# A change to a kernel

A Trainium2 kernel in Tile. Each change is traced through the code before it is run; then its result is given, and at the end why.

## The inputs

From the reference program:

~~~python
D_MODEL = 1024
BATCH = 1
SEQ = 512
DEPTH = 2
N_MIXERS = 2
N_RWKV_LAYERS = (DEPTH + 1) // 2
N_DSA_LAYERS = DEPTH // 2
N_META = 16
D_FF = 2816
NORM_EPS = 1e-6
HEAD_DIM = 64
ROPE_DIM = HEAD_DIM // 4
ROPE_THETA = 500000.0
RWKV_HEADS = D_MODEL // HEAD_DIM
D_DECAY_LORA = 64
D_AAA_LORA = 64
D_GATE_LORA = 160
RWKV_LN_EPS = 64e-5
ATT_HEADS = D_MODEL // HEAD_DIM
ATT_KV_HEADS = 4
ATT_GROUP = ATT_HEADS // ATT_KV_HEADS
IDX_HEADS = 8
IDX_DIM = 64
TOPK_MAX = 256
Q_BLOCK = 128
ATT_Q_W = ATT_HEADS * HEAD_DIM
ATT_KV_W = ATT_KV_HEADS * HEAD_DIM
IDX_Q_W = IDX_HEADS * IDX_DIM
ATT_SPLITS = (ATT_Q_W, ATT_Q_W + ATT_KV_W, ATT_Q_W + 2 * ATT_KV_W,
              ATT_Q_W + 2 * ATT_KV_W + IDX_Q_W, ATT_Q_W + 2 * ATT_KV_W + IDX_Q_W + IDX_DIM)
ATT_IN_W = ATT_Q_W + 2 * ATT_KV_W + IDX_Q_W + IDX_DIM + IDX_HEADS
kernel_name = "hybrid_rwkv7_dsa_macaron"
_drawn_inputs = setup_inputs
def setup_inputs(seed: int = 0) -> dict:
    key = jax.random.key(seed)
    ks = jax.random.split(key, 32)
    f32 = jnp.float32
    def nrm(k, shape, scale):
        return jax.random.normal(k, shape, f32) * scale
    D = D_MODEL
    A = N_RWKV_LAYERS
    S = N_DSA_LAYERS
    return {
        "x": nrm(ks[0], (BATCH, SEQ, D), 1.0),
        "meta": nrm(ks[1], (N_META, D), 1.0),
        "norm_g": 1.0 + nrm(ks[2], (DEPTH, 3, D), 0.02),
        "ffn_w_in": nrm(ks[3], (DEPTH, 2, D, 2 * D_FF), D ** -0.5),
        "ffn_w_out": nrm(ks[4], (DEPTH, 2, D_FF, D), D_FF ** -0.5),
        "rk_mix": jax.random.uniform(ks[5], (A, 6, D), f32),
        "rk_w_r": nrm(ks[6], (A, D, D), D ** -0.5),
        "rk_w_k": nrm(ks[7], (A, D, D), D ** -0.5),
        "rk_w_v": nrm(ks[8], (A, D, D), D ** -0.5),
        "rk_w_o": nrm(ks[9], (A, D, D), D ** -0.5),
        "rk_w0": -0.6 + nrm(ks[10], (A, D), 0.3),
        "rk_w1": nrm(ks[11], (A, D, D_DECAY_LORA), D ** -0.5),
        "rk_w2": nrm(ks[12], (A, D_DECAY_LORA, D), 0.1 * D_DECAY_LORA ** -0.5),
        "rk_a0": nrm(ks[13], (A, D), 0.1),
        "rk_a1": nrm(ks[14], (A, D, D_AAA_LORA), D ** -0.5),
        "rk_a2": nrm(ks[15], (A, D_AAA_LORA, D), 0.1 * D_AAA_LORA ** -0.5),
        "rk_g1": nrm(ks[16], (A, D, D_GATE_LORA), D ** -0.5),
        "rk_g2": nrm(ks[17], (A, D_GATE_LORA, D), D_GATE_LORA ** -0.5),
        "rk_k_k": 0.85 + nrm(ks[18], (A, D), 0.05),
        "rk_k_a": 1.0 + nrm(ks[19], (A, D), 0.05),
        "rk_r_k": nrm(ks[20], (A, RWKV_HEADS, HEAD_DIM), 0.1),
        "rk_lnx_g": 1.0 + nrm(ks[21], (A, D), 0.02),
        "rk_lnx_b": nrm(ks[22], (A, D), 0.02),
        "at_w_in": nrm(ks[23], (S, D, ATT_IN_W), D ** -0.5),
        "at_q_g": 1.0 + nrm(ks[24], (S, HEAD_DIM), 0.02),
        "at_k_g": 1.0 + nrm(ks[25], (S, HEAD_DIM), 0.02),
        "at_w_o": nrm(ks[26], (S, ATT_Q_W, D), ATT_Q_W ** -0.5),
    }
def setup_inputs(seed=0):
    import zlib
    import numpy as np
    out = dict(_drawn_inputs(seed))
    spreads = {}
    factors = {'rk_w1': 5.015,
     'rk_w2': 4.946,
     'rk_k_k': 5.362,
     'rk_lnx_g': 3.678,
     'rk_lnx_b': 3.611,
     'at_q_g': 8.0,
     'at_k_g': 8.0}
    for name, (base, spread) in spreads.items():
        noise = np.random.default_rng([zlib.crc32(name.encode()), seed]).standard_normal(out[name].shape)
        drawn = base * np.exp(spread * noise) if base else spread * noise
        out[name] = __import__('jax').numpy.asarray(drawn.astype(out[name].dtype))
    for name, factor in factors.items():
        out[name] = (out[name] * factor).astype(out[name].dtype)
    return out
~~~

## The kernel

This version passes the check below. Parts that the changes do not touch are left out, as marked.

~~~python
import math
from contextlib import ExitStack
import numpy as np
import concourse.bass as bass
import concourse.tile as tile
from concourse import mybir
from concourse._compat import with_exitstack
F32 = mybir.dt.float32
F32R = mybir.dt.float32r
I32 = mybir.dt.int32
AF = mybir.ActivationFunctionType
OP = mybir.AluOpType
AX = mybir.AxisListType
D = 1024
DT = 8
T = 528
NMETA = 16
FF = 2816
FT = 22
# ... lines 20 to 33 stand in the diff
OKA, HW0, HA0 = 152, 160, 168
# ... lines 35 to 55 stand in the diff
    wa2 = [("wa2", m) for m in range(DT)]
    s = [("d", "wk", d) for d in range(DT)]
    for m in range(3, DT):
        for half in range(2):
            s.append(("m", "wk", m, half))
            s += [lora.pop(0) for _ in range(2) if lora]
    for key, at in (("wv", (2, 6, 11, 12, 13, 14, 15)), ("wr", (1,))):
        for d in range(DT):
            s.append(("d", key, d))
# ... lines 65 to 70 left out
def proj_blocks():
    out = []
    for kind, *a in proj_steps():
# ... lines 74 to 81 left out
        elif kind == "g1":
            out += [blk("g1", a[0], m) for m in range(2)]
    return out
def out_blocks():
    s = [blk("g2", k, m) for m in range(DT) for k in range(2)]
    return s + [blk("wo", d, m) for m in range(DT) for d in range(DT)]
def idx_blocks():
    return [("idx", d, g * 292, (g + 1) * 292) for g in range(2) for d in range(DT)]
def kvq_blocks():
# ... lines 91 to 99 stand in the diff
    units, width = [], 0
    for name, *args in stages:
        for piece in f[name](*args):
            w = piece[3] - piece[2]
            if not units or width + w > 1024:
                units.append([])
                width = 0
            units[-1].append((piece, width))
            width += w
    return units
def unit_width(u):
# ... lines 111 to 136 stand in the diff
        while self.nhi <= min(last, n - 1):
            while self.nraw < min(self.nlo + self.raw_bufs, n):
                self._load(self.nraw)
                self.nraw += 1
            r = self.raw[self.nhi]
            hi = self.pool.tile([128, 1024], F32R, name="whi", bufs=self.bufs)
            self.nc.scalar.activation(hi[:, :r.shape[1]], r, AF.Copy)
            self.hi[self.nhi] = hi
            self.nhi += 1
    def split(self, last):
        while self.nlo <= min(last, len(self.units) - 1):
            self.round(self.nlo)
            r = self.raw.pop(self.nlo)
            w = r.shape[1]
            lo = self.pool.tile([128, 1024], F32R, name="wlo", bufs=self.bufs)
            self.nc.vector.tensor_sub(lo[:, :w], r, self.hi[self.nlo][:, :w].bitcast(F32))
            self.lo[self.nlo] = lo
            self.nlo += 1
    def prefetch(self):
        if self.pos < len(self.flat):
            self.split(self.flat[self.pos][0] + self.ahead)
    def take(self, piece):
# ... lines 159 to 166 stand in the diff
class Lag:
    def __init__(self):
        self.queue = []
    def later(self, ticks, f):
        self.queue.append([ticks, f])
    def tick(self):
        now, keep = [], []
        for e in self.queue:
            e[0] -= 1
            (now if e[0] <= 0 else keep).append(e)
        self.queue = keep
        for _, f in now:
            f()
    def flush(self):
        while self.queue:
            self.tick()
class Split:
    def __init__(self, pool, n, r, name, bufs=1):
        self.t0 = r[0]
        self.hi = pool.tile([128, n, r[1] - r[0]], F32R, name=name + "_hi", bufs=bufs)
        self.lo = pool.tile([128, n, r[1] - r[0]], F32R, name=name + "_lo", bufs=bufs)
    def at(self, k, r):
        s = slice(r[0] - self.t0, r[1] - self.t0)
        return self.hi[:, k, s], self.lo[:, k, s]
# ... lines 191 to 208 left out
    return np.concatenate([np.asarray(c[k], np.float32) for k, _ in CST], 1)
@with_exitstack
def trunk(ctx, tc, wall, units, h0, vec, cstd, gqk, out, stop=None, pace=(1.0, 1.0, 1.0, 1.0, 1.0)):
    nc = tc.nc
    consts = ctx.enter_context(tc.tile_pool(name="consts", bufs=1))
    wpool = ctx.enter_context(tc.tile_pool(name="wpool", bufs=1))
    work = ctx.enter_context(tc.tile_pool(name="work", bufs=2))
    psum = ctx.enter_context(tc.tile_pool(name="psum", bufs=1, space=bass.MemoryType.PSUM))
    dram = ctx.enter_context(tc.tile_pool(name="dram", bufs=1, space=bass.MemoryType.DRAM))
# ... lines 218 to 224 stand in the diff
    nc.gpsimd.dma_start(vecs[:, :152], vec)
    cst = {}
    def load_constants(pool, *keys):
        c0 = 0
        for k, w in CST:
            if k in keys:
                cst[k] = pool.tile([128, w], F32, name=k)
                nc.gpsimd.dma_start(cst[k], cstd[:, c0:c0 + w])
            c0 += w
    load_constants(consts, "ident", "bd", "mask", "reset", "hsel")
    ident, bd, mask = cst["ident"], cst["bd"], cst["mask"]
    nc.vector.tensor_scalar(vecs[:, OKA:OKA + 8], vecs[:, KA:KA + 8], -1.0, 1.0, op0=OP.mult, op1=OP.add)
    nc.vector.tensor_scalar(vecs[:, HW0:HW0 + 16], vecs[:, W0:W0 + 16], 0.5, None, op0=OP.mult)
    ones = consts.tile([128, 128], F32, name="ones")
    nc.vector.memset(ones, 1.0 / D)
    small = consts.tile([128, 4], F32, name="small")
    EHALF = math.exp(-0.5)
    for i, v in enumerate((EHALF / 4, -EHALF / 2, EHALF / 2)):
        nc.vector.memset(small[:, i:i + 1], v)
    qtr, nhalf, phalf = (small[:, i:i + 1] for i in range(3))
    scrL = dram.tile([9, 2, 8, CH, CH], F32, name="scrL")
# ... lines 246 to 258 stand in the diff
        nc.tensor.matmul(p, w[0], x[0], start=first, stop=False)
        nc.tensor.matmul(p, w[0], x[1], start=False, stop=False)
        nc.tensor.matmul(p, w[1], x[0], start=False, stop=last)
    def split(hi, lo, src, gp=False):
        nc.scalar.activation(hi, src, AF.Copy)
        if gp:
            nc.gpsimd.tensor_tensor(lo, src, hi.bitcast(F32), op=OP.subtract)
        else:
            nc.vector.tensor_sub(lo, src, hi.bitcast(F32))
    def newton(y, x, it, a):
        nc.vector.tensor_scalar(it, x.bitcast(I32), 1, None, op0=OP.logical_shift_right)
        nc.vector.tensor_scalar(y.bitcast(I32), it, -1.0, 1597463007.0, op0=OP.mult, op1=OP.add)
        for _ in range(3):
            nc.vector.tensor_mul(a, x, y)
            nc.vector.scalar_tensor_tensor(a, a, -0.5, y, op0=OP.mult, op1=OP.mult)
            nc.vector.scalar_tensor_tensor(y, a, 1.5, y, op0=OP.add, op1=OP.mult)
    class Norm:
        def __init__(self, i):
            self.gcol = NG + 8 * i
            self.ss, self.last, self.rstd = {}, {}, {}
        def add(self, d, r, lag=None):
            n = r[1] - r[0]
# ... lines 281 to 287 stand in the diff
                nc.scalar.activation(t[:, :n], hs, AF.Square)
                if 0 < d < DT - 1:
                    add = lambda: nc.vector.tensor_add(self.ss[r][:, :n], self.ss[r][:, :n], t[:, :n])
                    lag.later(1, add) if lag else add()
            lag.later(1, square) if lag else square()
        def stat(self, r, keep=True):
            if r in self.rstd:
                return
# ... lines 296 to 343 stand in the diff
            nc.scalar.activation(g[:, :n], pg[:, :n], AF.Silu)
# ... lines 345 to 437 stand in the diff
            credit += c * pace
            while bg is not None and credit > 0:
                x = next(bg, "end")
                if x == "end":
                    bg = None
                elif x is None:
                    credit = 0.0
                    break
# ... lines 446 to 451 stand in the diff
                assert x is not None
    def until(g, flag, have):
        while g is not None and flag not in have:
            x = next(g, "end")
            assert x is not None and x != "end"
# ... lines 457 to 466 left out
    def proj(R, norm, sp, core, XB):
        r, n, pad, nch = R.r, R.n, R.pad, R.nch
        hn2 = [core.tile([128, 4, 1 + 288], F32, name="ynat", bufs=2) for _ in range(2)]
        hn = [hn2[d // 4][:, d % 4] for d in range(DT)]
        for i in range(2):
            if pad:
# ... lines 473 to 479 stand in the diff
            x = work.tile([128, 288], F32, name="tb", bufs=4)
            nc.vector.scalar_tensor_tensor(x[:, :n], xx[d // 4][:, d % 4, :n], col(MIX + 8 * i + d),
                                           hn[d][:, 1:1 + n], op0=OP.mult, op1=OP.add)
            hi = sp.tile([128, 288], F32R, name="xm_hi", bufs=XB)
            lo = sp.tile([128, 288], F32R, name="xm_lo", bufs=XB)
            def make():
                split(hi[:, :n], lo[:, :n], x[:, :n], gp=True)
# ... lines 487 to 527 left out
            lf = work.tile([128, 288], F32, name="ta")
# ... lines 529 to 537 left out
            s = work.tile([128, 288], F32, name="ta")[:, :n]
            e = work.tile([128, 288], F32, name="tb", bufs=4)[:, :n]
# ... lines 540 to 565 left out
        ps, dec, pl, pg = {}, {}, None, None
        for kind, *st in proj_steps():
            if kind == "d":
                key, d = st
                if d == 0:
                    ps = {m: bank() for m in range(3)}
# ... lines 572 to 579 left out
            elif kind == "m":
                key, m, half = st
# ... lines 582 to 593 left out
            elif kind == "lora":
                key, d = st
# ... lines 596 to 611 left out
            else:
                d = st[0]
                pg = pg or (bank(), bank())
# ... lines 615 to 624 left out
    def prep(R, core):
        n, nch = R.n, R.nch
        q = 96 if R.pad else 128
        nq = n // q
        expand = core.tile([128, 1024], F32, name="prod")
        nc.sync.dma_start(expand[:16], cstd[:16, CST_EXPAND:])
        def squares(m):
            t = work.tile([128, 288], F32, name="pa" if m % 2 else "pb", bufs=1)[:, :n]
            nc.scalar.activation(chunks(t), R.BKV[:, m, :nch, 1], AF.Square, scale=col(KK + m))
            return t
        pss = bbank()
        pv = pss[:, :nq * 16].rearrange("p (q h) -> p q h", h=16)
# ... lines 637 to 648 stand in the diff
        it = work.tile([128, 3, 16], I32, name="kri", bufs=1)[:q, :nq]
        a2 = work.tile([128, 3, 16], F32, name="kra", bufs=1)[:q, :nq]
        newton(rn, ss, it, a2)
        yield 2500
        prt = bbank()
        for i in range(nq):
            nc.tensor.transpose(prt[:16, i * q:(i + 1) * q], rn[:, i], ident[:q, :q])
        rt = work.tile([128, 288], F32, name="wx", bufs=1)[:16]
# ... lines 657 to 694 left out
        for c0, c1, t0 in parts:
# ... lines 696 to 717 left out
    def scan(R, core, S):
# ... lines 719 to 722 left out
        def tiles():
# ... lines 724 to 735 left out
        nxt = tiles()
# ... lines 737 to 740 left out
        for c in range(R.nch):
            bkn, uv = nxt
            more = c + 1 < R.nch
            ry = bbank("ry")
# ... lines 745 to 756 left out
            if more:
                nxt = tiles()
# ... lines 759 to 776 left out
            s3 = sp_.rearrange("p (m i) -> p m i", i=64)
# ... lines 778 to 837 left out
        for m0 in range(0, DT, 4):
# ... lines 839 to 860 left out
    def outproj(R, sp, nxt):
# ... lines 862 to 867 left out
        for m in range(DT):
# ... lines 869 to 872 left out
            t = work.tile([128, 288], F32, name="ta")
# ... lines 874 to 877 left out
            split(hi[:, :n], lo[:, :n], t[:, :n])
            xs[m] = (hi[:, :n], lo[:, :n])
            yield 2 * 339
        for m in range(DT):
            p = bank()
            for d in range(DT):
                mm3(p[:, :n], W.take(blk("wo", d, m)), xs[d], d == 0, d == DT - 1)
            residual(m, r, p[:, pad:n], 1.0)
# ... lines 886 to 932 stand in the diff
    TOK = [(0, 16), (16, 144), (144, 272), (272, 400), (400, 528)]
    load_constants(at, "causal", "cos", "sin")
    gb = at.tile([128, 2, 64], F32, name="gb")
    nc.gpsimd.dma_start(gb, gqk.rearrange("(o a) b -> o a b", o=1).broadcast_to([128, 2, 64]))
    kT = at.tile([128, 4, T], F32, name="kT")
    V = at.tile([128, 5, 256], F32, name="V")
    kiT = at.tile([128, T], F32, name="kiT")
    qiT = [at.tile([128, 4, 128], F32, name=f"qiT{i}") for i in range(4)]
    wi = at.tile([128, 4, 8], F32, name="wi")
    qT = {}
    have = set()
    def rope(x, nh, k, i):
        xv = x.rearrange("p (h e) -> p h e", e=64)[:k, :, 0:16].rearrange("p h (a e) -> p h a e", e=8)
        cs_, sn = (cst[q][:k, None, 8 * i:8 * i + 8].unsqueeze(1).to_broadcast([k, nh, 2, 8])
                   for q in ("cos", "sin"))
        t = work.tile([128, 288], F32, name="pa", bufs=1)
        tv = t.rearrange("p (q h a e) -> p q h a e", q=2, a=2, e=8)
        tc_, ts = (tv[:k, q, :nh] for q in range(2))
        nc.vector.tensor_tensor(tc_, xv, cs_, op=OP.mult)
# ... lines 952 to 980 stand in the diff
        kc = 512 if i else 0
        rope(q[:, 0:kc + 64], kc // 64 + 1, k, i)
        nc.vector.tensor_copy(q[:k, kc + 64:kc + 128], q[:k, kc:kc + 64])
        yield 2500
        p = bbank()
        nc.tensor.transpose(p[:, :k], q[:k, kc:kc + 128], ident[:k, :k])
        nc.scalar.activation(kiT[:, TOK[i][0]:TOK[i][1]], p[:, :k], AF.Copy)
        if i:
            p = bbank()
            pv = p.rearrange("p (m t) -> p m t", t=128)
            for m in range(4):
                nc.tensor.transpose(pv[:, m], q[:, 128 * m:128 * m + 128], ident)
            nc.scalar.activation(qiT[i - 1], pv, AF.Copy)
        yield 800
# ... lines 995 to 997 left out
    def select(i):
# ... lines 999 to 1016 left out
        for t in range(TOPK // 8):
            src = sc if t == 0 else wk
# ... lines 1019 to 1026 left out
    def qknorm(dst, p, k, nh, which):
# ... lines 1028 to 1030 left out
        ss, rs, tt = (st[:k, j, :nh] for j in range(3))
        sq = at.tile([128, 512], F32, name="qsq", bufs=1)
        v3 = lambda ap: ap.rearrange("p (h e) -> p h e", e=64)
        nc.scalar.activation(sq[:k, :w_], p, AF.Square)
        nc.vector.tensor_reduce(ss, v3(sq[:k, :w_]), axis=AX.X, op=OP.add)
        nc.vector.tensor_scalar(ss, ss, 1.0 / 64, EPS, op0=OP.mult, op1=OP.add)
        newton(rs, ss, it, tt)
        nc.vector.tensor_tensor(v3(dst), v3(p), rs.unsqueeze(2).to_broadcast([k, nh, 64]), op=OP.mult)
        nc.vector.tensor_tensor(v3(dst), v3(dst), gb[:k, which:which + 1].to_broadcast([k, nh, 64]), op=OP.mult)
    todo = []
    def flush():
        for f in todo:
# ... lines 1043 to 1059 stand in the diff
            nc.scalar.activation(qT[i][:, 4 * (g - 1):4 * g], pv, AF.Copy)
            if g == 2:
                have.add(("q", i))
        for g in range(3):
            tl = [i for i in toks if i or g == 0]
            ps = {i: bank() for i in tl}
            for d in range(DT):
# ... lines 1067 to 1073 stand in the diff
                yield 650 * len(tl)
# ... lines 1075 to 1086 stand in the diff
                    qknorm(x, ps[i], k, 8, 0)
                    rope(x, 8, k, i)
                    todo.append(lambda i=i, g=g, x=x: heads_q(i, g, x))
                yield 1000
    def attend(i, XO):
# ... lines 1092 to 1094 left out
        on = at.tile([128, 16, 64], F32, name="on", bufs=1)
        sm = at.tile([128, 2, 8], F32, name="sm", bufs=1)
        pr, pt, po = {}, {}, {}
        def logits(hh):
# ... lines 1099 to 1102 left out
            for j, (s0, s1) in enumerate(sg):
                p = bbank()
                nc.tensor.matmul(p[:, :s1 - s0], qT[i][half, c], kT[half, g, s0:s1], start=True, stop=True)
                nc.vector.tensor_tensor_reduce(out=lg[:, s0:s1], in0=p[:, :s1 - s0], in1=b[:, s0:s1],
                                               scale=1.0, scalar=-3e38, op0=OP.add, op1=OP.max,
# ... lines 1108 to 1164 left out
    def ao(XO, r, nxt):
        for m in range(DT):
            p = bank()
            for d in range(DT):
                mm3(p[:, :256], W.take(blk("ao", d, m)), XO.at(d, r), d == 0, d == DT - 1)
            residual(m, r, p[:, :256], 1.0)
            nxt.add(m, r)
            yield 8 * 339
    def chain(*gs):
        for g in gs:
            yield from g
# ... lines 1176 to 1208 stand in the diff
        return a.reshape(-1, DT, 128).transpose(2, 0, 1).reshape(128, -1)
    def pad(a, rows, width, c0=0):
        z = np.zeros((rows, width), np.float32)
        z[:a.shape[0], c0:c0 + a.shape[1]] = a
        return z
    mats = {}
# ... lines 1215 to 1234 left out
def kernel(**inputs):
    import concourse.bacc as bacc
    from concourse.bass_utils import run_bass_kernel_spmd
    arrays, mats = lay_out(inputs)
    units = plan()
# ... lines 1240 to 1248 left out
~~~

## The check

Each version is built for the chip and then run in the instruction-level simulator with its race detector on. The run must end, and the outputs must be finite and agree with the reference within bounds. A version can fail by a data race, a semaphore race, a deadlock, NaN or inf, wrong values, a read of memory that it has not written, or a refusal by the build. The simulator fills memory that was never written with NaN and refuses most reads of bytes that still belong to an earlier tile. Tile gives a tile its slot at its first write; tiles of one tag take their slots in the order in which the code first writes them, while other ready work may be reordered; a deadlock over slots is found when the kernel is built.

## Change 1, to the kernel above

~~~diff
--- before.py
+++ after.py
@@ -20,14 +20,13 @@
 NTOK = 512
 A = (0, 272)
 B = (272, 528)
-AB = (A, B)
 QA = (16, 272)
 QB = (272, 528)
 EPS = 1e-6
 BIG = 1e30
 TOPK = 128
 CH = 32
-GROUPS1 = ((0, 6), (6, 12), (12, 18), (18, 22))
+GROUPS = ((0, 6), (6, 12), (12, 18), (18, 22))
 IDX_W = 584
 KVQ_W = 512
 NG, MIX, W0, A0, KK, KA, RK, LNG, LNB = 0, 48, 96, 104, 112, 120, 128, 136, 144
@@ -35,21 +34,20 @@
 NVEC = 176
 def blk(key, k, m):
     return (key, k, m * 128, (m + 1) * 128)
-def ffn_blocks(l, j, both):
+def ffn_blocks(l, j, groups=(0, 4)):
     win, wout = f"win{l}{j}", f"wout{l}{j}"
-    nhead = 2 if both else 4
     out = []
-    for g, (f0, f1) in enumerate(GROUPS1):
+    for g in range(*groups):
+        f0, f1 = GROUPS[g]
         tiles = []
         for f in range(f0, f1):
             tiles += [f, FT + f]
         if g == 0:
-            out += [blk(win, d, m) for d in range(DT) for m in tiles[:nhead]]
-            tiles = tiles[nhead:]
+            out += [blk(win, d, m) for d in range(DT) for m in tiles[:4]]
+            tiles = tiles[4:]
         out += [blk(win, d, m) for m in tiles for d in range(DT)]
-        pair = 0 if both and g == len(GROUPS1) - 1 else 2
-        out += [blk(wout, f, m) for f in range(f0, f1) for m in range(pair)]
-        out += [blk(wout, f, m) for m in range(pair, DT) for f in range(f0, f1)]
+        out += [blk(wout, f, m) for f in range(f0, f1) for m in range(2)]
+        out += [blk(wout, f, m) for m in range(2, DT) for f in range(f0, f1)]
     return out
 def proj_steps():
     lora = [("lora", key, d) for key in ("lw", "la") for d in range(DT)]
@@ -91,9 +89,9 @@
     return [("kvq", d, g * KVQ_W, (g + 1) * KVQ_W) for g in range(3) for d in range(DT)]
 def ao_blocks():
     return [blk("ao", d, m) for m in range(DT) for d in range(DT)]
-STAGES = (("ffn", 0, 0, False), ("proj",), ("ffn", 0, 0, False), ("out",), ("proj",), ("ffn", 0, 1, False),
-          ("out",), ("ffn", 0, 1, False), ("ffn", 1, 0, True), ("idx",), ("kvq",), ("kvq",),
-          ("ao",), ("ffn", 1, 1, False), ("ao",), ("ffn", 1, 1, False))
+STAGES = (("ffn", 0, 0), ("proj",), ("ffn", 0, 0), ("out",), ("proj",), ("ffn", 0, 1), ("out",), ("ffn", 1, 0),
+          ("ffn", 0, 1), ("idx",), ("kvq",), ("ffn", 1, 0), ("ao",), ("idx",), ("kvq",),
+          ("ffn", 1, 1, (0, 3)), ("ao",), ("ffn", 1, 1, (3, 4)), ("ffn", 1, 1))
 def plan(stages=STAGES):
     f = {"ffn": ffn_blocks, "proj": proj_blocks, "out": out_blocks, "idx": idx_blocks, "kvq": kvq_blocks,
          "ao": ao_blocks}
@@ -111,26 +109,27 @@
     (_, _, c0, c1), at = u[-1]
     return at + c1 - c0
 def pack(units, mats):
-    wall = np.empty((128, sum(unit_width(u) for u in units)), np.float32)
-    c = 0
+    wall, c = np.empty(128 * sum(unit_width(u) for u in units), np.float32), 0
     for u in units:
+        w = unit_width(u)
+        t = wall[c:c + 128 * w].reshape(128, w)
         for (key, k, c0, c1), at in u:
-            wall[:, c + at:c + at + c1 - c0] = mats[key][k * 128:(k + 1) * 128, c0:c1]
-        c += unit_width(u)
+            t[:, at:at + c1 - c0] = mats[key][k * 128:(k + 1) * 128, c0:c1]
+        c += 128 * w
     return wall
 class Weights:
     def __init__(self, nc, pool, wall, units, raw_bufs, bufs, ahead):
         self.nc, self.pool, self.wall, self.units = nc, pool, wall, units
         self.raw_bufs, self.bufs, self.ahead = raw_bufs, bufs, ahead
         self.flat = [(u, p) for u, unit in enumerate(units) for p in unit]
-        self.cols = np.concatenate([[0], np.cumsum([unit_width(u) for u in units])])
+        self.start = 128 * np.concatenate([[0], np.cumsum([unit_width(u) for u in units])])
         self.pos = self.nraw = self.nhi = self.nlo = 0
         self.raw, self.hi, self.lo = {}, {}, {}
     def _load(self, u):
         n = unit_width(self.units[u])
         r = self.pool.tile([128, 1024], F32, name="wraw", bufs=self.raw_bufs)
-        c0 = int(self.cols[u])
-        self.nc.sync.dma_start(r[:, :n], self.wall[:, c0:c0 + n])
+        c0 = int(self.start[u])
+        self.nc.sync.dma_start(r[:, :n], self.wall[c0:c0 + 128 * n].rearrange("(p n) -> p n", n=n))
         self.raw[u] = r[:, :n]
     def round(self, last):
         n = len(self.units)
@@ -159,8 +158,8 @@
         u, (p, at) = self.flat[self.pos]
         assert p == piece, (self.pos, p, piece)
         self.split(u + self.ahead)
-        if self.ahead == 2 and at >= 512:
-            self.round(u + 3)
+        if at >= 512:
+            self.round(u + self.ahead + 1)
         self.pos += 1
         s = slice(at, at + piece[3] - piece[2])
         return self.hi[u][:, s], self.lo[u][:, s]
@@ -218,7 +217,7 @@
     ctx.enter_context(tc.manual_schedule())
     W = Weights(nc, wpool, wall, units, raw_bufs=3, bufs=4, ahead=2)
     h = consts.tile([128, DT, T], F32, name="h")
-    for r in AB:
+    for r in (A, B):
         for d in range(0, DT, 4):
             nc.scalar.dma_start(h[:, d:d + 4, r[0]:r[1]], h0[:, d:d + 4, r[0]:r[1]])
     vecs = consts.tile([128, NVEC], F32, name="vecs")
@@ -246,13 +245,8 @@
     scrT = dram.tile([9, 2, 8, CH, CH], F32, name="scrT")
     def col(c):
         return vecs[:, c:c + 1]
-    state = {"wide": False, "n": 0}
     def bank():
-        tag = "acc"
-        if state["wide"]:
-            tag = ("acc", "acc", "acc", "acc", "bg", "bg", "bg", "ry")[state["n"] % 8]
-            state["n"] += 1
-        return psum.tile([128, 512], F32, name=tag, bufs={"acc": 4, "bg": 3, "ry": 1}[tag])
+        return psum.tile([128, 512], F32, name="acc", bufs=4)
     def bbank(tag="bg"):
         return psum.tile([128, 512], F32, name=tag, bufs={"bg": 3, "ry": 1}[tag])
     def mm3(p, w, x, first, last):
@@ -281,7 +275,7 @@
             hs = h[:, d, r[0]:r[1]]
             def square():
                 if d == 0 or d == DT - 1:
-                    t = work.tile([128, 272], F32, name="rstd" if d else "ss", bufs=3 if d else 2)
+                    t = work.tile([128, 272], F32, name="last" if d else "ss", bufs=2)
                     (self.last if d else self.ss)[r] = t
                 else:
                     t = work.tile([128, 272], F32, name="sq", bufs=1)
@@ -296,48 +290,52 @@
             n = r[1] - r[0]
             q = 68 if n == 272 else 128
             nq = n // q
-            p = bank()
-            for j in range(nq):
-                t = slice(j * q, j * q + q)
-                nc.tensor.matmul(p[:q, j:j + 1], self.ss[r][:, t], ones[:, 0:1], start=True, stop=True)
-            for j in range(nq):
-                t = slice(j * q, j * q + q)
-                nc.tensor.matmul(p[:q, 4 + j:5 + j], self.last[r][:, t], ones[:, 0:1], start=True, stop=True)
+            p = bbank()
+            for src, c in ((self.ss[r], 0), (self.last[r], 4)):
+                for j in range(nq):
+                    nc.tensor.matmul(p[:q, c + j:c + j + 1], src[:, j * q:j * q + q], ones[:, 0:1],
+                                     start=True, stop=True)
             st = work.tile([128, 3, 4], F32, name="nst", bufs=1)
             it = work.tile([128, 4], I32, name="nsti", bufs=1)
             x, y, a = (st[:q, j, :nq] for j in range(3))
             nc.vector.tensor_scalar(x, p[:q, :nq], EPS, None, op0=OP.add)
             nc.vector.tensor_add(x, x, p[:q, 4:4 + nq])
             newton(y, x, it[:q, :nq], a)
+            def spread():
+                p = bbank()
+                for j in range(nq):
+                    nc.tensor.matmul(p[:, j * q:j * q + q], y[:, j:j + 1].to_broadcast([q, 128]), ident[:q, :q],
+                                     start=True, stop=True)
+                self.rstd[r] = p
+                if keep:
+                    self.rstd[r] = work.tile([128, 272], F32, name="rstd", bufs=2)
+                    nc.scalar.activation(self.rstd[r][:, :n], p[:, :n], AF.Copy)
+            if keep:
+                return spread
             W.prefetch()
-            p = bank()
-            for j in range(nq):
-                nc.tensor.matmul(p[:, j * q:j * q + q], y[:, j:j + 1].to_broadcast([q, 128]), ident[:q, :q],
-                                 start=True, stop=True)
-            self.rstd[r] = p
-            if keep:
-                self.rstd[r] = work.tile([128, 272], F32, name="rstd", bufs=3)
-                nc.scalar.activation(self.rstd[r][:, :n], p[:, :n], AF.Copy)
+            spread()
         def apply(self, d, r, dst):
             n = r[1] - r[0]
             nc.vector.scalar_tensor_tensor(dst, h[:, d, r[0]:r[1]], col(self.gcol + d), self.rstd[r][:, :n],
                                            op0=OP.mult, op1=OP.mult)
-        def to(self, X, r, gp=False):
+        def to(self, X, r):
             self.stat(r, keep=False)
             n = r[1] - r[0]
-            for d in range(DT):
-                t = work.tile([128, 288], F32, name="ta")
-                self.apply(d, r, t[:, :n])
-                split(*X.at(d, r), t[:, :n])
+            ts = {}
+            for d in range(DT + 1):
+                if d < DT:
+                    ts[d] = work.tile([128, 288], F32, name="tb", bufs=4)
+                    self.apply(d, r, ts[d][:, :n])
+                if d:
+                    split(*X.at(d - 1, r), ts[d - 1][:, :n])
     def residual(m, r, p, c):
         s = slice(*r)
         nc.vector.scalar_tensor_tensor(h[:, m, s], p, c, h[:, m, s], op0=OP.mult, op1=OP.add)
-    def ffn(l, j, ranges, X, HID, nxt, prior=None, done=None, mid=None):
+    def ffn(l, j, r, X, HID, nxt=None, done=None, groups=(0, 4)):
         win, wout = f"win{l}{j}", f"wout{l}{j}"
-        ln = {r: r[1] - r[0] for r in ranges}
+        n = r[1] - r[0]
         lag = Lag()
-        def gate_up(pg, pu, f, r):
-            n = ln[r]
+        def gate_up(pg, pu, f):
             g = work.tile([128, 288], F32, name="ta")
             t = work.tile([128, 288], F32, name="tb", bufs=4)
             hi, lo = HID.at(f, r)
@@ -345,93 +343,58 @@
             lag.later(1, lambda: nc.vector.tensor_mul(t[:, :n], g[:, :n], pu[:, :n]))
             lag.later(2, lambda: nc.scalar.activation(hi, t[:, :n], AF.Copy))
             lag.later(3, lambda: nc.vector.tensor_sub(lo, t[:, :n], hi.bitcast(F32)))
-        both = len(ranges) == 2
-        cost = 4 * 339 * len(ranges)
-        def finish(m, r, p, last):
-            residual(m, r, p[:, :ln[r]], 0.5)
+        def finish(m, p, last):
+            residual(m, r, p[:, :n], 0.5)
             if last and nxt:
                 nxt.add(m, r, lag)
             if last and done:
                 done(m, r)
-        for g, (f0, f1) in enumerate(GROUPS1):
+        cost = 4 * 339
+        for g in range(*groups):
+            f0, f1 = GROUPS[g]
             fs = list(range(f0, f1))
             if g == 0:
-                k = 1 if both else 2
-                tiles = [m for f in fs[:k] for m in (f, FT + f)]
-                ws = {}
-                for ri, r in enumerate(ranges):
-                    ps = [bank() for _ in tiles]
+                tiles = [m for f in (0, 1) for m in (f, FT + f)]
+                ps = [bank() for _ in tiles]
+                for d in range(DT):
+                    for m, p in zip(tiles, ps):
+                        mm3(p[:, :n], W.take(blk(win, d, m)), X.at(d, r), d == 0, d == DT - 1)
+                    yield cost
+                for i in range(2):
+                    gate_up(ps[2 * i], ps[2 * i + 1], i)
+                fs = fs[2:]
+            for f in fs:
+                ps = []
+                for m in (f, FT + f):
+                    ps.append(bank())
                     for d in range(DT):
-                        for m, p in zip(tiles, ps):
-                            if ri == 0:
-                                ws[d, m] = W.take(blk(win, d, m))
-                            mm3(p[:, :ln[r]], ws[d, m], X.at(d, r), d == 0, d == DT - 1)
-                        if ri == 0 and d == 2 and prior:
-                            prior()
-                        lag.tick()
-                        yield len(tiles) * 339
-                    for i in range(k):
-                        gate_up(ps[2 * i], ps[2 * i + 1], i, r)
-                fs = fs[k:]
-            for f in fs:
-                ps = {}
-                for part in (0, 1):
-                    m = part * FT + f
-                    for r in ranges:
-                        ps[part, r] = bank()
-                    for d in range(DT):
-                        w = W.take(blk(win, d, m))
-                        for r in ranges:
-                            mm3(ps[part, r][:, :ln[r]], w, X.at(d, r), d == 0, d == DT - 1)
+                        mm3(ps[-1][:, :n], W.take(blk(win, d, m)), X.at(d, r), d == 0, d == DT - 1)
                         if d % 4 == 3:
                             lag.tick()
                             yield cost
-                for r in ranges:
-                    gate_up(ps[0, r], ps[1, r], f - f0, r)
-            last = g == len(GROUPS1) - 1
-            if not (last and both):
-                ps = {(m, r): bank() for m in range(2) for r in ranges}
+                gate_up(*ps, f - f0)
+            last = g == len(GROUPS) - 1
+            ps = [bank() for m in range(2)]
+            for f in range(f0, f1):
+                if f == f1 - 1:
+                    lag.flush()
+                for m in range(2):
+                    mm3(ps[m][:, :n], W.take(blk(wout, f, m)), HID.at(f - f0, r), f == f0, f == f1 - 1)
+                if f % 2:
+                    lag.tick()
+                    yield cost
+            for m in range(2):
+                lag.later(1, lambda m=m, p=ps[m]: finish(m, p, last))
+            for m in range(2, DT):
+                p = bank()
                 for f in range(f0, f1):
-                    if f == f1 - 1:
-                        lag.flush()
-                    for m in range(2):
-                        w = W.take(blk(wout, f, m))
-                        for r in ranges:
-                            mm3(ps[m, r][:, :ln[r]], w, HID.at(f - f0, r), f == f0, f == f1 - 1)
-                    if f % 2:
+                    mm3(p[:, :n], W.take(blk(wout, f, m)), HID.at(f - f0, r), f == f0, f == f1 - 1)
+                    if f == f0 + 2:
                         lag.tick()
                         yield cost
-                for (m, r), p in ps.items():
-                    lag.later(1, lambda m=m, r=r, p=p: finish(m, r, p, last))
-                for m in range(2, DT):
-                    ps = {r: bank() for r in ranges}
-                    for f in range(f0, f1):
-                        w = W.take(blk(wout, f, m))
-                        for r in ranges:
-                            mm3(ps[r][:, :ln[r]], w, HID.at(f - f0, r), f == f0, f == f1 - 1)
-                        if f == f0 + 2:
-                            lag.tick()
-                            yield cost
-                    for r, p in ps.items():
-                        lag.later(1, lambda m=m, r=r, p=p: finish(m, r, p, last))
-                if last:
-                    lag.flush()
-            else:
+                lag.later(1, lambda m=m, p=p: finish(m, p, last))
+            if last:
                 lag.flush()
-                for m0 in (0, 4):
-                    ws = {}
-                    for ri, r in enumerate(ranges):
-                        for m in range(m0, m0 + 4):
-                            p = bank()
-                            for f in range(f0, f1):
-                                if ri == 0:
-                                    ws[f, m] = W.take(blk(wout, f, m))
-                                mm3(p[:, :ln[r]], ws[f, m], HID.at(f - f0, r), f == f0, f == f1 - 1)
-                            residual(m, r, p[:, :ln[r]], 0.5)
-                            nxt.add(m, r)
-                            yield 339 * (f1 - f0)
-                            if mid and m == 5 and ri:
-                                mid()
     def run(main, bg=None, pace=1.0):
         credit = 0.0
         for c in main:
@@ -446,6 +409,13 @@
                 else:
                     credit -= x
         return bg
+    def early(main, norm, r, at=3):
+        for i, c in enumerate(main):
+            if i == at:
+                spread = norm.stat(r)
+            if i == at + 4:
+                spread()
+            yield c
     def drain(g):
         if g is not None:
             for x in g:
@@ -473,7 +443,10 @@
                 nc.gpsimd.memset(hn2[i][:, :, 0:1 + pad], 0.0)
             else:
                 nc.vector.tensor_copy(hn2[i][:, :, 0:1], hnlast[:, 4 * i:4 * i + 4])
-        norm.stat(r)
+        if r not in norm.rstd:
+            spread = norm.stat(r)
+            W.prefetch()
+            spread()
         xx = [core.tile([128, 4, 288], F32, name="bu", bufs=2) for _ in range(2)]
         xm, late = {}, []
         def mix(i, d):
@@ -637,12 +610,12 @@
         t = squares(0)
         for m in range(DT):
             nxt = squares(m + 1) if m < DT - 1 else None
-            yield 1000
+            yield 1000 if m else 7000
             for i in range(nq):
                 nc.tensor.matmul(pv[:q, i, 2 * m:2 * m + 2], t[:, i * q:(i + 1) * q], cst["hsel"],
                                  start=True, stop=True)
             t = nxt
-        yield 500
+        yield 1500
         ss = work.tile([128, 3, 16], F32, name="kss", bufs=1)[:q, :nq]
         rn = work.tile([128, 3, 16], F32, name="krn", bufs=1)[:q, :nq]
         nc.vector.tensor_scalar(ss, pv[:q], 1e-24, None, op0=OP.max)
@@ -886,47 +859,38 @@
             nxt.add(m, r)
             yield 8 * 339
     norms = [Norm(i) for i in range(6)]
-    for r in AB:
+    for r in (A, B):
         for d in range(DT):
             norms[0].add(d, r)
-    def ffn_stage(l, j, r, nxt, name, bg=None, pace=1.0, done=None, X=None):
+    def ffn_stage(l, j, r, nxt, name, bg=None, pace=1.0, other=None):
         with tc.tile_pool(name=name, bufs=1) as sp:
-            X = X or Split(sp, DT, r, "x")
+            X = Split(sp, DT, r, "x")
             HID = Split(sp, 6, r, "hid")
             norms[3 * l + 2 * j].to(X, r)
-            return run(ffn(l, j, (r,), X, HID, nxt, done=done), bg, pace)
+            main = ffn(l, j, r, X, HID, nxt)
+            return run(early(main, *other) if other else main, bg, pace)
     with tc.tile_pool(name="core", bufs=1) as core:
         S = core.tile([128, DT, 64], F32, name="S")
         nc.gpsimd.memset(S, 0.0)
         RA, RB = Range(A), Range(B)
-        ffn_stage(0, 0, A, norms[1], "f00a")
+        ffn_stage(0, 0, A, norms[1], "f00a", other=(norms[0], B))
         bgA = core_gen(RA, core, S)
         with tc.tile_pool(name="pA", bufs=1) as sp:
             bgA = run(proj(RA, norms[1], sp, core, 12), bgA, pace[0])
         bgA = ffn_stage(0, 0, B, norms[1], "f00b", bgA, pace[1])
         drain(bgA)
         with tc.tile_pool(name="oA", bufs=1) as sp:
-            run(outproj(RA, sp, norms[2]))
+            run(early(outproj(RA, sp, norms[2]), norms[1], B))
         bgB = core_gen(RB, core, S)
         with tc.tile_pool(name="pB", bufs=1) as sp:
-            bgB = run(proj(RB, norms[1], sp, core, 12), bgB, pace[0])
+            bgB = run(early(proj(RB, norms[1], sp, core, 12), norms[2], A), bgB, pace[0])
         bgB = ffn_stage(0, 1, A, norms[3], "f01a", bgB, pace[1])
         drain(bgB)
         with tc.tile_pool(name="oB", bufs=1) as sp:
-            run(outproj(RB, sp, norms[2]))
-        ffn_stage(0, 1, B, norms[3], "f01b")
+            run(early(outproj(RB, sp, norms[2]), norms[3], A))
+    ffn_stage(1, 0, A, norms[4], "f10a", other=(norms[2], B))
+    ffn_stage(0, 1, B, norms[3], "f01b", other=(norms[4], A))
     if stop == "l0":
-        nc.sync.dma_start(out, h[:, :, 16:])
-        return
-    state["wide"] = True
-    with tc.tile_pool(name="f10", bufs=1) as sp:
-        X = Split(sp, DT, (0, T), "x")
-        HID = Split(sp, 6, (0, T), "hid")
-        norms[3].to(X, A)
-        W.ahead = 1
-        run(ffn(1, 0, AB, X, HID, norms[4], prior=lambda: norms[3].to(X, B), mid=lambda: norms[4].stat(A)))
-        W.ahead = 2
-    if stop == "f1":
         nc.sync.dma_start(out, h[:, :, 16:])
         return
     at = ctx.enter_context(tc.tile_pool(name="at", bufs=1))
@@ -952,29 +916,29 @@
         nc.vector.tensor_tensor(ts, xv, sn, op=OP.mult)
         nc.vector.tensor_sub(xv[:, :, 0], tc_[:, :, 0], ts[:, :, 1])
         nc.vector.tensor_add(xv[:, :, 1], tc_[:, :, 1], ts[:, :, 0])
-    def idx(X, QI):
+    def idx(X, QI, toks):
         for g in range(2):
-            ps = [bank() for _ in range(4 + g)]
+            tl = [i for i in toks if i or g]
+            ps = {i: bank() for i in tl}
             for d in range(DT):
                 w = W.take(("idx", d, g * 292, (g + 1) * 292))
-                for i in range(5 if g else 4):
-                    tok = TOK[i + 1] if i < 4 else TOK[0]
-                    k = tok[1] - tok[0]
-                    xh, xl = X[i > 1 if i < 4 else 0].at(d, tok)
-                    wh, wl = (w[0], w[1]) if i < 4 else (w[0][:, 220:292], w[1][:, 220:292])
-                    o = ps[i][:k, :292] if i < 4 else ps[i][:k, :72]
+                for i in tl:
+                    k = TOK[i][1] - TOK[i][0]
+                    xh, xl = X.at(d, TOK[i])
+                    wh, wl = (w[0], w[1]) if i else (w[0][:, 220:292], w[1][:, 220:292])
+                    o = ps[i][:k, :292 if i else 72]
                     nc.tensor.matmul(o, xh, wh, start=d == 0, stop=False)
                     nc.tensor.matmul(o, xl, wh, start=False, stop=False)
                     nc.tensor.matmul(o, xh, wl, start=False, stop=d == DT - 1)
-                yield 1500
-            for i in range(4):
-                if g == 0:
-                    nc.scalar.activation(QI[i + 1][:, 0:292], ps[i][:, :292], AF.Copy)
+                yield 400 * len(tl)
+            for i in tl:
+                if not i:
+                    nc.scalar.activation(QI[i][:16, 0:64], ps[i][:16, 0:64], AF.Copy)
+                elif g == 0:
+                    nc.scalar.activation(QI[i][:, 0:292], ps[i][:, :292], AF.Copy)
                 else:
-                    nc.scalar.activation(QI[i + 1][:, 292:576], ps[i][:, 0:284], AF.Copy)
-                    nc.scalar.activation(wi[:, i], ps[i][:, 284:292], AF.Copy, scale=8 ** -0.5 * 64 ** -0.5)
-            if g:
-                nc.scalar.activation(QI[0][:16, 0:64], ps[4][:16, 0:64], AF.Copy)
+                    nc.scalar.activation(QI[i][:, 292:576], ps[i][:, 0:284], AF.Copy)
+                    nc.scalar.activation(wi[:, i - 1], ps[i][:, 284:292], AF.Copy, scale=8 ** -0.5 * 64 ** -0.5)
     def idx_heads(i, QI):
         k = TOK[i][1] - TOK[i][0]
         q = QI[i]
@@ -1043,17 +1007,14 @@
             f()
         todo.clear()
     def kvq(X, toks):
-        def heads_k(i, k, x):
-            kd = at.tile([128, 4, 2, 64], F32, name="qsq", bufs=1)
-            nc.vector.tensor_copy(kd[:k], x[:k, 0:256].rearrange("p (h e) -> p h e", e=64)[:, :, None, :]
-                                  .to_broadcast([k, 4, 2, 64]))
-            p = bank()
+        def heads_k(i, k, kd):
+            p = bbank()
             pv = p.rearrange("p (m t) -> p m t", t=128)
             for m in range(4):
                 nc.tensor.transpose(pv[:, m, :k], kd[:k, m].rearrange("p a e -> p (a e)"), ident[:k, :k])
             nc.scalar.activation(kT[:, :, TOK[i][0]:TOK[i][1]], pv[:, :, :k], AF.Copy)
         def heads_q(i, g, x):
-            p = bank()
+            p = bbank()
             pv = p.rearrange("p (m t) -> p m t", t=128)
             for m in range(4):
                 nc.tensor.transpose(pv[:, m], x[:, 128 * m:128 * m + 128], ident)
@@ -1067,7 +1028,7 @@
                 w = W.take(("kvq", d, g * KVQ_W, (g + 1) * KVQ_W))
                 for i in tl:
                     k = TOK[i][1] - TOK[i][0]
-                    xh, xl = X[i > 2].at(d, TOK[i])
+                    xh, xl = X.at(d, TOK[i])
                     nc.tensor.matmul(ps[i][:k], xh, w[0], start=d == 0, stop=False)
                     nc.tensor.matmul(ps[i][:k], xl, w[0], start=False, stop=False)
                     nc.tensor.matmul(ps[i][:k], xh, w[1], start=False, stop=d == DT - 1)
@@ -1075,12 +1036,15 @@
             flush()
             for i in tl:
                 k = TOK[i][1] - TOK[i][0]
-                x = at.tile([128, 512], F32, name="qk", bufs=3)
+                x = at.tile([128, 512], F32, name="qk" if g else "on", bufs=3 if g else 1)
                 if g == 0:
                     nc.scalar.activation(V[:k, i], ps[i][:k, 256:512], AF.Copy)
                     qknorm(x[:k, 0:256], ps[i][:k, 0:256], k, 4, 1)
                     rope(x[:, 0:256], 4, k, i)
-                    todo.append(lambda i=i, k=k, x=x: heads_k(i, k, x))
+                    kd = at.tile([128, 4, 2, 64], F32, name="qk", bufs=3)
+                    nc.vector.tensor_copy(kd[:k], x[:k, 0:256].rearrange("p (h e) -> p h e", e=64)[:, :, None, :]
+                                          .to_broadcast([k, 4, 2, 64]))
+                    todo.append(lambda i=i, k=k, kd=kd: heads_k(i, k, kd))
                 else:
                     if g == 1:
                         qT[i] = at.tile([128, DT, 128], F32, name=f"qT{i}")
@@ -1176,33 +1140,128 @@
     def write(m, r):
         if m % 2:
             nc.sync.dma_start(out[:, m - 1:m + 1, r[0] - 16:r[1] - 16], h[:, m - 1:m + 1, r[0]:r[1]])
-    sp = ctx.enter_context(tc.tile_pool(name="xq", bufs=1))
-    X = []
-    for r, name in ((A, "xa"), (B, "xb")):
-        X.append(Split(sp, DT, r, name))
-        norms[4].to(X[-1], r)
+    xq = ctx.enter_context(tc.tile_pool(name="xq", bufs=1))
+    hid = ctx.enter_context(tc.tile_pool(name="hid", bufs=1))
     XO = {}
     def attend_range(q, i, name):
         while ("q", i + 1) not in have:
             yield None
-        XO[q] = Split(sp, DT, q, name)
+        XO[q] = Split(xq, DT, q, name)
         yield from attend(i, XO[q])
         yield from attend(i + 1, XO[q])
-    with tc.tile_pool(name="qi", bufs=1) as qp:
-        QI = [qp.tile([128, 640 if i else 128], F32, name=f"QI{i}") for i in range(5)]
-        run(idx(X, QI))
-        state["wide"] = False
-        bg = chain(*(idx_heads(i, QI) for i in range(5)), select(0), select(1), attend_range(QA, 1, "xa"),
-                   select(2), select(3), attend_range(QB, 3, "xb"))
-        bg = run(kvq(X, (0, 1, 2)), bg, pace[2])
-    bg = run(kvq(X, (3, 4)), bg, pace[3])
-    flush()
-    until(bg, ("o", 2), have)
-    run(ao(XO[QA], QA, norms[5]), bg, pace[4])
-    bg = ffn_stage(1, 1, QA, None, "f11a", bg, pace[4], done=write, X=Split(sp, DT, QA, "xa"))
+    def late(main, n=2):
+        for i, c in enumerate(main):
+            if i == n:
+                flush()
+            yield c
+    XA = Split(xq, DT, A, "xa")
+    if stop == 's1':
+        nc.sync.dma_start(out, h[:, :, 16:])
+        return
+    norms[4].to(XA, A)
+    if stop == 's2':
+        nc.sync.dma_start(out, h[:, :, 16:])
+        return
+    QI = dict(zip((1, 2, 0), (xq.tile([128, 3, 640], F32, name="xb_hi")[:, i] for i in range(3))))
+    if stop == 's3':
+        nc.sync.dma_start(out, h[:, :, 16:])
+        return
+    run(early(idx(XA, QI, (0, 1, 2)), norms[3], B))
+    if stop == 's4':
+        nc.sync.dma_start(out, h[:, :, 16:])
+        return
+    bg = chain(*(idx_heads(i, QI) for i in (0, 1, 2)), select(0), select(1), attend_range(QA, 1, "xa"))
+    if stop == 's5':
+        nc.sync.dma_start(out, h[:, :, 16:])
+        return
+    bg = run(kvq(XA, (0, 1, 2)), bg, pace[2])
+    if stop == 's6':
+        nc.sync.dma_start(out, h[:, :, 16:])
+        return
+    XB = Split(xq, DT, B, "xb")
+    if stop == 's7':
+        nc.sync.dma_start(out, h[:, :, 16:])
+        return
+    norms[3].to(XB, B)
+    if stop == 's8':
+        nc.sync.dma_start(out, h[:, :, 16:])
+        return
+    bg = run(late(ffn(1, 0, B, XB, Split(hid, 6, B, "hid"), norms[4])), bg, pace[3])
+    if stop == 's9':
+        nc.sync.dma_start(out, h[:, :, 16:])
+        return
     drain(bg)
+    if stop == 's10':
+        nc.sync.dma_start(out, h[:, :, 16:])
+        return
+    run(early(ao(XO[QA], QA, norms[5]), norms[4], B))
+    if stop == 's11':
+        nc.sync.dma_start(out, h[:, :, 16:])
+        return
+    XB = Split(xq, DT, B, "xb")
+    if stop == 's12':
+        nc.sync.dma_start(out, h[:, :, 16:])
+        return
+    norms[4].to(XB, B)
+    if stop == 's13':
+        nc.sync.dma_start(out, h[:, :, 16:])
+        return
+    QI.update(zip((3, 4), (xq.tile([128, 2, 640], F32, name="xa_hi")[:, i] for i in range(2))))
+    if stop == 's14':
+        nc.sync.dma_start(out, h[:, :, 16:])
+        return
+    run(early(idx(XB, QI, (3, 4)), norms[5], QA))
+    if stop == 's15':
+        nc.sync.dma_start(out, h[:, :, 16:])
+        return
+    bg = chain(idx_heads(3, QI), idx_heads(4, QI), select(2), select(3), attend_range(QB, 3, "xb"))
+    if stop == 's16':
+        nc.sync.dma_start(out, h[:, :, 16:])
+        return
+    bg = run(kvq(XB, (3, 4)), bg, pace[2])
+    if stop == 's17':
+        nc.sync.dma_start(out, h[:, :, 16:])
+        return
+    XA = Split(xq, DT, QA, "xa")
+    if stop == 's18':
+        nc.sync.dma_start(out, h[:, :, 16:])
+        return
+    norms[5].to(XA, QA)
+    if stop == 's19':
+        nc.sync.dma_start(out, h[:, :, 16:])
+        return
+    HID = Split(hid, 6, QA, "hid")
+    if stop == 's20':
+        nc.sync.dma_start(out, h[:, :, 16:])
+        return
+    bg = run(late(ffn(1, 1, QA, XA, HID, None, groups=(0, 3))), bg, pace[4])
+    if stop == 's21':
+        nc.sync.dma_start(out, h[:, :, 16:])
+        return
+    drain(bg)
+    if stop == 's22':
+        nc.sync.dma_start(out, h[:, :, 16:])
+        return
     run(ao(XO[QB], QB, norms[5]))
-    ffn_stage(1, 1, QB, None, "f11b", done=write, X=Split(sp, DT, QB, "xb"))
+    if stop == 's23':
+        nc.sync.dma_start(out, h[:, :, 16:])
+        return
+    run(early(ffn(1, 1, QA, XA, HID, None, done=write, groups=(3, 4)), norms[5], QB, 1))
+    if stop == 's24':
+        nc.sync.dma_start(out, h[:, :, 16:])
+        return
+    XB = Split(xq, DT, QB, "xb")
+    if stop == 's25':
+        nc.sync.dma_start(out, h[:, :, 16:])
+        return
+    norms[5].to(XB, QB)
+    if stop == 's26':
+        nc.sync.dma_start(out, h[:, :, 16:])
+        return
+    run(ffn(1, 1, QB, XB, Split(hid, 6, QB, "hid"), None, done=write))
+    if stop == 's27':
+        nc.sync.dma_start(out, h[:, :, 16:])
+        return
 def lay_out(i):
     f = {k: np.asarray(v) for k, v in i.items()}
     def cols(a):
~~~

### Trace

1. Hunks in order.
 - Constants: `AB` goes, `GROUPS1` becomes `GROUPS`, and `ffn_blocks` takes `groups`.
 - `STAGES` is reordered, and ffn 1,1 is split into (0,3) and (3,4).
 - `pack` and `_load` make `wall` flat, one contiguous block per unit. `take` rounds at `ahead + 1`.
 - `bank()` keeps only "acc" (4). `Norm` gets tags "last" (2), "rstd" (2) and "ss" (2), uses `bbank`, and defers `spread`.
 - `Norm.to` uses tag "tb". `ffn` handles one range and takes `groups`. `early` is new.
 - `proj` and `prep` get new stat code and yield costs. The layer stages are reordered.
 - `idx` and `kvq` work per range. The `kd` tile uses tag "qk", and the K tile uses "on".
 - The tail uses pools "xq" and "hid", with QI placed in tags xb_hi and xa_hi, `late`, and many `stop` returns.

2. Weight order. The calls are ffn00 A, proj, ffn00 B, out, proj, ffn01 A, out, ffn10 A, ffn01 B, idx, kvq, ffn10 B, ao, idx, kvq, ffn11 groups 0-2, ao, ffn11 group 3, ffn11 whole. `STAGES` lists the same nineteen. Inside group 0, both sides take tiles 0, 22, 1, 23 per d, then m-major. The wout part takes m = 0, 1 per f, then m = 2..7. The assert in `take` holds.

3. Flat `wall`. A unit of width 1024 occupies 128*1024 elements from `start[u]`, row p at p*1024. `rearrange("(p n) -> p n", n=n)` reads it back the same way. The DRAM declaration is in lines left out.

4. Does `early` ever call `None`? With `keep` left true, as `early` calls it, `stat` returns None only when r is already in `rstd`. The pairs are norms[0] B, [1] B, [2] A, [3] A, [2] B, [4] A, [3] B, [4] B, [5] QA and [5] QB, each once and each before its `to` or `proj`. `ao` has yields 0..7, so at = 3 reaches spread at 7. In group 3 of ffn 1,1, at = 1 gives spread at 5, and 16 yields come from the four f alone. Every spread runs.

5. Do "ss", "last" and "rstd" with two slots deadlock? While `ao(QA)` runs, norms[4].ss[B] is live until index 3 and norms[5].ss[QA] is written at m = 0: two. In f10a, norms[2].ss[B] is read at index 3, long before norms[4].ss[A]. For "rstd", norms[0] B and norms[1] A overlap. No third is live, so no wait forms a cycle.

6. PSUM tag "bg" is shared between main and background. In `proj` B, stat runs at index 3, when the new core generator has little input. `idx` has no background beside it. `heads_q` runs in `kvq` and in `late`; attend cannot have begun, since `have.add(("q", i))` happens inside `heads_q` itself for g == 2. `idx_heads` uses each bank before its next yield. How many banks `select` keeps open is in lines left out.

7. "acc" in `ffn`. After the first four banks, the two gate banks are freed by Silu at once and the up banks at the first tick. The next f opens one bank, runs d = 0..3, then ticks, so the multiply is issued before a second bank is needed. Four slots suffice.

8. Tag reuse in "xq". QI 1, 2, 0 need 3*640 = 1920 floats in xb_hi; Split B needs 8*256 = 2048. They are read by `idx_heads`, with about 3300 cost each, 9900 in all, while `kvq` A gives 18600 + 12400 + 12400 = 43400 at pace 1. They are finished before `norms[3].to(XB, B)`. XO[QA] takes tag xa only after the last `kvq` read of XA. QI 3, 4 come after `ao` has read XO[QA]. XA for QA comes after `idx_heads` 3 and 4. The QI columns read, up to 576:640, are written by the copy in `idx_heads`; token 0 uses 0:128 only.

9. `kvq` tags. K token x in "on" is consumed into `kd` before the next token. Three `kd` fill "qk" and are flushed before g = 1 writes its x. The attend tile `on` of the first range lives only after `kvq` A and before the drain, that of the second only after `kvq` B and before its drain. PSUM is read by ScalarE and VectorE only, and `kd` is an SBUF copy, so the operands are legal.

10. Order of layers. ffn10 A touches only h columns 0:272, while ffn01 B touches 272:528. Range A's attention needs keys up to 272 by causality; the extents in `select` and `attend` are left out. The earlier version already began attend on A before K of tokens 3 and 4 existed.

11. Deferred work in `ffn` with a partial group range. Residual updates go through `lag.later(1, lambda m=m, p=p: finish(m, p, last))`. Does each run for `groups=(0, 3)`? In that call g takes 0, 1, 2.
 - After g = 0, finish(7) is queued; g = 1 ticks after d = 3 of its first tile and runs it.
 - After g = 1, the first tick of g = 2 does the same.
 - In g = 2, f0 = 12 and f1 = 18. finish(0) and finish(1) run at the tick for m = 2 at f == 14; finish(2) runs at m = 3, and so on, with finish(6) at m = 7.
 - finish(7) is queued after the last matmul of m = 7. No tick follows. `if last: lag.flush()` is guarded by `last = g == len(GROUPS) - 1`, that is 2 == 3, false. The generator ends.

12. Could anything else run that closure? `lag` is a local `Lag()`. The later call with `groups=(3, 4)` builds a fresh one. The global `flush()` in `late` walks `todo`, not `lag`. `drain(bg)` advances the background only. So the update `residual(7, QA, p, 0.5)` for hidden tiles 12..17 is never issued.

13. Effect. h[:, 7, 16:272] lacks half the wout product of 6 of the 22 hidden tiles. The bank was written and never read, so no slot stalls and no NaN arises. Group 3 adds its own part, `done=write` sends h[:, 6:8] out, and 128 channels of 256 tokens are short. With unit-scale normed input and D**-0.5 weights the loss is roughly 0.5 * 0.6 * sqrt(6/22), about 0.15 per element, far above split-fp32 rounding. It bears on no other range.

14. Weighing. Slots, banks, weight order and first writers close where printed. The dropped closure occurs on every schedule and leaves finite values. The forecast is a run that ends with output channels 896..1023 of the first 256 tokens wrong.

Verdict before the run: it gives wrong values (chance of passing: 5 in 100).

### Result

The version deadlocked.

~~~text
DeadlockException: Deadlock detected!
Tile xb_hi_18776 (needed by I-18868, InstActivation from kernel.py::938) is waiting for a slot of tag 'xb_hi' (without tag= or offset=, a tile's tag is its name) of pool 'xq' (bufs=1); all of that tag's slots are held by xb_hi_18775.
Tile wraw_18905 (needed by I-18906, InstDMACopy from kernel.py::132) is waiting for a slot of tag 'wraw' (without tag= or offset=, a tile's tag is its name) of pool 'wpool' (bufs=3); all of that tag's slots are held by wraw_18794, wraw_18838, wraw_18872.
If the tiles on a line above must be live at the same time, raise bufs= for their tag or give some of them another tag.
  line 1303, in kernel: with tile.TileContext(nc) as tc:
~~~

## Trying a fix

`xb_hi_18776` waits for the one slot of tag `xb_hi`, held by `xb_hi_18775`. The change's `QI = dict(zip(...))` line calls `xq.tile([128, 3, 640], ...)` inside its generator, so three whole tiles arise. `idx` writes `QI[1]`, then `QI[2]` in the copy I-18868, while `idx_heads` still has to read `QI[1]` later in the program. The second line is likely a consequence: `wraw_18905` needs one of three raw slots, whose rounding copies queue behind I-18868 on ScalarE. More bufs would cost space; one shared tile, sliced, is what the shape intends. `QI.update` repeats the slip with `xa_hi`. Apart from the message, trace steps 11 and 12 hold: `groups=(0, 3)` drops the last closure, so the flush must follow the call's own last group.

~~~diff
--- before.py
+++ after.py
@@ -394,5 +394,5 @@
                         yield cost
                 lag.later(1, lambda m=m, p=p: finish(m, p, last))
-            if last:
+            if g == groups[1] - 1:
                 lag.flush()
     def run(main, bg=None, pace=1.0):
@@ -1163,5 +1163,6 @@
         nc.sync.dma_start(out, h[:, :, 16:])
         return
-    QI = dict(zip((1, 2, 0), (xq.tile([128, 3, 640], F32, name="xb_hi")[:, i] for i in range(3))))
+    qi = xq.tile([128, 3, 640], F32, name="xb_hi")
+    QI = dict(zip((1, 2, 0), (qi[:, i] for i in range(3))))
     if stop == 's3':
         nc.sync.dma_start(out, h[:, :, 16:])
@@ -1207,5 +1208,6 @@
         nc.sync.dma_start(out, h[:, :, 16:])
         return
-    QI.update(zip((3, 4), (xq.tile([128, 2, 640], F32, name="xa_hi")[:, i] for i in range(2))))
+    qi = xq.tile([128, 2, 640], F32, name="xa_hi")
+    QI.update(zip((3, 4), (qi[:, i] for i in range(2))))
     if stop == 's14':
         nc.sync.dma_start(out, h[:, :, 16:])
~~~

Each tag then has one tile per phase: 1920 and 1280 floats fit in the 2048 and 2176 that the Splits already claim. The later Splits are first written after `idx_heads` has read its slices. The flush issues `finish(7)` of hidden tiles 12..17 with `last` false, so nothing is written out early. The remaining risk is a further deadlock in the tail, over slots in `select` or `attend`, whose lines are left out, or a space total. A pass is more likely than not. Chance of passing: 77 in 100.

The patched version passed the check.

The build now completes and the outputs agree with the reference; the patched version was not run on a chip. The patch cures the slot fault, adds no order beyond the sharing that the change intended, and gives up no part of the change. Both QI tiles and the flush were tested together, so no hunk is proven alone. That the raw tiles' wait was a consequence stayed a likely reading, though it vanished too.

## Why change 1 failed

The deciding rule is a slot given at the first write and kept until the tile's last use, with `bufs=1` for the tag, where, under `manual_schedule()`, a later use of the held tile stands behind the waiting write on the same engine. It comes from the code, the statement of the check and the message. Before the change, pool `qi` gave every QI tile its own name, `f"QI{i}"`, and so its own tag.

Deferred closures run only at a tick or a flush. Before the change each `ffn` call ran all groups, so `last` became true in each.

On a chip. The build stops while the instructions are being ordered, so no program exists and nothing reaches a chip.

The trace in hindsight. Step 8 went wrong: "QI 1, 2, 0 need 3*640 = 1920 floats in xb_hi". It took the shape as one tile and checked size and reuse against `Split`, without counting how often `xq.tile(...)` is evaluated. The printed `for i in range(3)` gives three calls, so the cycle could be seen before the run. Its sentence on QI 3, 4 missed the same slip in `xa_hi`, and step 14's "Slots, banks, weight order and first writers close where printed" was false for slots, and so was its forecast of a run that ends.

The fault of steps 11 and 12 agrees with the code, but the failing version never reached it, since a build deadlock is met before any value. The patched version does not have it, because its flush follows the last group of each call. No run had the QI repair without that flush, so the wrong values of step 13 were not observed.

To carry over. When a change takes several views of a tile through a comprehension or generator, count how often the `tile()` call itself is evaluated, then compare the tiles live together with `bufs` of that tag.
